# A change to a kernel

A Trainium2 kernel in raw Bass. Each change is traced through the code before it is run; then its result is given, and at the end why.

## The inputs

From the reference program:

~~~python
D_MODEL = 1024
BATCH = 1
SEQ = 512
DEPTH = 1
GRID_W = 64
CTX_LEN = 256
D_MIX = D_MODEL
RET_DIM = 64
RET_WIDTH = D_MIX // 2
RET_HEADS = RET_WIDTH // RET_DIM
RWKV_DIM = 64
RWKV_WIDTH = D_MIX - RET_WIDTH
RWKV_HEADS = RWKV_WIDTH // RWKV_DIM
DECAY_LORA = 64
ICLR_LORA = 64
GATE_LORA = 128
CHUNK = 128
CONV_W = 3
N_EXPERTS = 16
EC_CAPACITY = 2
D_EXPERT = D_MODEL
ROPE_BASE = 10000.0
NORM_EPS = 1e-6
RWKV_GN_EPS = 64e-5
RET_COLS = 5 * RET_WIDTH
RWKV_SPLITS = (RWKV_WIDTH, RWKV_WIDTH, RWKV_WIDTH, DECAY_LORA, DECAY_LORA, ICLR_LORA, GATE_LORA, GATE_LORA)
RWKV_COLS = sum(RWKV_SPLITS)
D_IN = RET_COLS + RWKV_COLS
DEPTH_2 = 2
N_MIXERS = 3
HEAD_DIM = 64
EPS = 1e-6
NEG_INF = -1e30
A_HEADS = D_MODEL // HEAD_DIM
A_WINDOWS = (128, 512, 2048)
A_DILATIONS = (1, 4, 16)
A_GROUPS = len(A_WINDOWS)
ROPE_THETA = 500000.0
ROPE_DIMS = HEAD_DIM // 4
B_CONV_WIDTH = 3
C_Q_HEADS = D_MODEL // HEAD_DIM
C_KV_HEADS = 4
C_THETA = 10000.0
Q_BLOCK = 128
D_FF = 4 * D_MODEL
def setup_inputs(seed=0):
    out = dict(first_inputs(seed))
    for name, value in second_inputs(seed + 1).items():
        if name != "x":
            out[name + "_2"] = value
    return out
def setup_inputs(seed=0):
    import zlib
    import numpy as np
    out = dict(_drawn_inputs(seed))
    spreads = {}
    factors = {'rwkv_lnx_b': 8.0,
     'norm1_2': 2.787,
     'a_q_gain_2': 8.0,
     'a_k_gain_2': 8.0,
     'norm2_2': 3.792}
    for name, (base, spread) in spreads.items():
        noise = np.random.default_rng([zlib.crc32(name.encode()), seed]).standard_normal(out[name].shape)
        drawn = base * np.exp(spread * noise) if base else spread * noise
        out[name] = __import__('jax').numpy.asarray(drawn.astype(out[name].dtype))
    for name, factor in factors.items():
        out[name] = (out[name] * factor).astype(out[name].dtype)
    return out
~~~

## The kernel

This version passes the check below. Parts that the changes do not touch are left out, as marked.

~~~python
from contextlib import ExitStack
import numpy as np
import concourse.bass as bass
from concourse import mybir
F32 = mybir.dt.float32
F32R = mybir.dt.float32r
U32 = mybir.dt.uint32
ALU = mybir.AluOpType
ACT = mybir.ActivationFunctionType
AX = mybir.AxisListType.X
P = 128
D = 1024
KD = D // P
T = 512
TC = 256
TA = T + TC
NT = T // P
NTC = TC // P
HD = 64
CH = 64
# ... lines 21 to 26 left out
RW_W = 512
# ... lines 28 to 33 left out
PW = 256
ROWS = 2
WIDE = 512
HK = KD // 2
HALO = 64
DECAY = float(np.exp(-0.5))
class Buffers:
    pass
class Tally:
    def __init__(self, sem):
        self.sem, self.n = sem, 0
# ... lines 45 to 53 left out
class Stream:
    def __init__(self, nc, slots, lo, hi, full, used, hi_ready, lo_ready):
        self.nc, self.slots, self.lo, self.hi = nc, slots, lo, hi
        self.full, self.used, self.hi_ready, self.lo_ready = full, used, hi_ready, lo_ready
        self.panels, self.landed, self.shape, self.order, self.split = [], [], [], [], []
        self.slot, self.before = [], []
# ... lines 60 to 64 left out
        first = len(self.panels)
# ... lines 66 to 83 left out
    def add(self, *pieces, split=True, row=PW, n_slot=SLOTS):
        self.place(pieces, (pieces[0][0].shape[0] // P, row, sum(src.shape[1] for src, _ in pieces)), split, n_slot)
# ... lines 86 to 88 left out
    def add_matrix(self, w, rows, c0, c1, split=True, n_slot=SLOTS):
        for c in range(c0, c1, PW):
            self.add((w[rows:rows + D, c:min(c + PW, c1)], 0), split=split, n_slot=n_slot)
    def add_wide(self, w, rows, c0, c1):
        for c in range(c0, c1, WIDE):
            for r in range(rows, rows + D, D // 2):
                self.add((w[r:r + D // 2, c:c + WIDE], 0), row=WIDE)
    def view(self, buf, p, used=False):
        k, row, w = self.shape[p]
        v = buf[:, 0:k * row].rearrange("p (k n) -> p k n", k=k)
        return v[:, :, 0:w] if used else v
    def load_until(self, sp, n):
        while self.loaded < len(self.panels) and self.before[self.loaded] < n and self.slot[self.loaded] < self.usable:
            p, s = self.loaded, self.slot[self.loaded]
            if self.before[p] >= 0:
                sp.wait_ge(self.used, self.before[p] + 1)
            for src, c in self.panels[p]:
                if c is None:
                    sp.dma_start(self.slots[s], src).then_inc(self.full[s], 16)
                    continue
                w = src.shape[1]
                sp.dma_start(self.view(self.slots[s], p)[:, :, c:c + w],
                             src.rearrange("(k p) n -> p k n", p=P)).then_inc(self.full[s], 16)
            self.loaded += 1
    def round_until(self, act, n):
        while self.rounded < len(self.split) and self.split[self.rounded] < n:
            q = self.rounded
            p = self.split[q]
            act.wait_ge(self.full[self.slot[p]], self.landed[p])
            if q >= 2:
                act.wait_ge(self.used, self.split[q - 2] + 1)
            self.nc.scalar.copy(self.view(self.hi[:, q % 2], p, True),
                                self.view(self.slots[self.slot[p]], p, True)).then_inc(self.hi_ready, 1)
            self.rounded += 1
    def reduce_until(self, pool, n):
        while self.reduced < len(self.split) and self.split[self.reduced] < n:
            q = self.reduced
            p = self.split[q]
            s = self.slot[p]
            pool.wait_ge(self.hi_ready, q + 1)
            self.nc.gpsimd.tensor_tensor(self.view(self.lo[:, s], p, True), self.view(self.slots[s], p, True),
                                         self.view(self.hi[:, q % 2], p, True).bitcast(F32), ALU.subtract).then_inc(self.lo_ready, 1)
            self.reduced += 1
# ... lines 132 to 136 left out
    def take_split(self, pe):
        p = self.taken
        q = self.order[p]
        pe.wait_ge(self.lo_ready, q + 1)
        self.taken += 1
        return self.view(self.hi[:, q % 2], p), self.view(self.lo[:, self.slot[p]], p)
# ... lines 143 to 147 left out
def dense_half(nc, dst, left, right, r):
    for a, b in ((0, 0), (0, 1), (1, 0)):
        for k in range(HK):
            last = nc.tensor.matmul(dst, left(a, HK * r + k), right(b, k), start=(r + a + b + k == 0),
                                    stop=(r == 1 and a == 1 and k == HK - 1))
    return last
def consts():
# ... lines 155 to 159 left out
    row, column = i[:, None] % CH, i[None, 0:CH]
    low = [np.zeros((P, 2, CH), f) for _ in range(9)]
# ... lines 162 to 213 left out
def param_rows(a):
    rows = [[("c", 8, a["c"]), ("c_ctx", 8, a["c_ctx"]), ("b_mod", 48, a["b_mod"]), ("gains", 32, a["norm_gains"])],
# ... lines 216 to 235 left out
def front(nc, g, a, h_all, h_hi, h_lo):
    sem, st = g.sem, g.stream
    p0, n_panel = st.taken, 2 * D // PW
# ... lines 239 to 243 left out
    copied = sem("params_copied")
# ... lines 245 to 256 left out
    rounded = sem("pre_mix_rounded")
    step = Tally(sem("front_steps"))
    rows = param_rows(a)
# ... lines 260 to 277 left out
        part = [tmp.enter_context(nc.psum_tensor(f"mod_part{i}", [66, P], F32)) for i in range(2)]
        mod_acc = [tmp.enter_context(nc.psum_tensor(f"mod_acc{i}", [P, n_panel, 2], F32)) for i in range(2)]
        acc = [tmp.enter_context(nc.psum_tensor(f"pre_mix_t{i}", [P, T], F32)) for i in range(3)]
# ... lines 281 to 411 left out
class TokenNorm:
    def __init__(self, nc, g, tmp, name, x, banks, gain, permuted, out=None, shift=None, hi=None, lo=None, xn=None, junk=None):
        sb = lambda n, s: tmp.enter_context(nc.sbuf_tensor(name + n, s, F32))
        self.nc, self.g, self.x, self.banks, self.gain, self.shift = nc, g, x, banks, gain, shift
        self.out, self.hi, self.lo = out, hi, lo
# ... lines 417 to 423 left out
        self.rounded = g.sem(name + "_rounded")
# ... lines 425 to 473 left out
class PostNorm:
    def __init__(self, nc, g, tmp, name, col, y, row, banks):
        sb = lambda n, s: tmp.enter_context(nc.sbuf_tensor(name + n, s, F32))
        self.nc, self.g, self.col, self.y, self.row, self.banks = nc, g, col, y, row, banks
        self.diag_ready = g.sem(name + "_diag_ready")
        self.spread = g.sem(name + "_spread")
        self.copied = g.sem(name + "_row_copied")
        self.squared = g.sem(name + "_squares")
        self.taken = g.sem(name + "_taken")
# ... lines 483 to 489 left out
    def spread_out(self, dve):
        self.nc.vector.tensor_tensor(self.diag[:], self.g.ident[:].unsqueeze(1).to_broadcast([P, KD, P]),
                                     self.col.unsqueeze(2).to_broadcast([P, KD, P]), ALU.mult).then_inc(self.diag_ready, 1)
    def rows(self, pe):
        pe.wait_ge(self.diag_ready, 1)
        for h in range(2):
            last = self.nc.tensor.matmul(self.banks[h], self.g.ones[:], self.diag[:, 4 * h:4 * h + 4].rearrange("p k c -> p (k c)"),
                                         start=True, stop=True)
        last.then_inc(self.spread, 1)
# ... lines 499 to 524 left out
    def add(self, dve, j, x, x_ready):
        c = self.rs[:, j:j + 1]
        dve.wait_ge(self.rooted, j + 1)
        self.step.link(dve, self.nc.vector.reciprocal(c, self.rt[:, j:j + 1]))
        dve.wait_ge(self.taken, self.ahead(j, 1) + 1)
        halves = x[:, j].rearrange("p (c t) -> p c t", c=2)
        self.nc.vector.scalar_tensor_tensor(halves, self.y[:, j], c, halves, ALU.mult, ALU.add).then_inc(x_ready, 1)
def retention_inputs(nc, g, hT, q_tok, k_tok, v_tok, gates, rope, loads):
    sem, st = g.sem, g.stream
    p0 = st.taken
    n_panel = RET_COLS // PW
# ... lines 536 to 540 left out
    with ExitStack() as tmp, nc.Block() as block:
        acc = [tmp.enter_context(nc.psum_tensor(f"ret_in{i}", [P, 512], F32)) for i in range(8)]
        prod = [tmp.enter_context(nc.sbuf_tensor(f"ret_rope{i}", [P, NT, RET_H, 32], F32)) for i in range(2)]
        parts = [(q_tok, NT), (k_tok, NTC + NT), (v_tok, NTC + NT)]
# ... lines 545 to 613 left out
    sem = g.sem
# ... lines 615 to 623 left out
        acc = [tmp.enter_context(nc.psum_tensor(f"ret_t{i}", [P, 4, P], F32)) for i in range(2)]
# ... lines 625 to 686 left out
    sem = g.sem
# ... lines 688 to 815 left out
def conv(nc, dve, step, g, idx, out, parts, n=P):
# ... lines 817 to 828 left out
def rwkv_project(nc, g, hT, low, rkv, loads, prep_of):
    sem, st = g.sem, g.stream
    p0 = st.taken
# ... lines 832 to 837 left out
    banks = [(5, 0, 1, 2), (3, 4, 5, 0), (1, 2, 3, 4), (5, 0, 1, 2)]
    convolved = [(0, 6, 12, 12), (15, 18, 30, 30), (30, 33, 45, 45), (45, 48, 60, 60)]
    with ExitStack() as tmp, nc.Block() as block:
        acc = [tmp.enter_context(nc.psum_tensor(f"rw_in{i}", [P, T], F32)) for i in range(6)]
        prep_banks = [tmp.enter_context(nc.psum_tensor(f"rw0_p{i}", [P, T], F32)) for i in range(2)]
# ... lines 843 to 889 left out
        def _(dve):
# ... lines 891 to 896 left out
            def pair(hp):
                v, kv, k, r = (acc[i] for i in banks[hp])
                dve.wait_ge(keyed, hp + 1)
                conv(nc, dve, step, g, 4 + hp, rkv[hp].k, [(k[:], TC, T), (kv[:, 0:TC], 0, TC)])
                conv(nc, dve, step, g, 8 + hp, rkv[hp].v, [(v[:], TC, T), (kv[:, TC:T], 0, TC)])
                dve.wait_ge(st.used, p0 + 2 * hp + 4)
                conv(nc, dve, step, g, hp, rkv[hp].r, [(r[:], 0, T)])
# ... lines 904 to 945 left out
class RwkvPrep:
    def __init__(self, nc, g, hp, f, low, par, restart, temps, banks):
        nm = f"rw{hp}_"
        self.nc, self.g, self.hp, self.f, self.low, self.par, self.restart = nc, g, hp, f, low, par, restart
        self.banks = banks
# ... lines 951 to 1045 left out
    def accumulate(self, dve, d):
# ... lines 1047 to 1056 left out
        V.tensor_tensor(e2, e0, sg, ALU.subtract).then_inc(self.exps_in, 1)
# ... lines 1058 to 1069 left out
    def keep_bonus(self, dve):
        dve.wait_ge(self.sums_done, 2)
        self.nc.vector.tensor_tensor(self.f.bonus, self.banks[0][0][:], self.f.v[:, self.lat], ALU.mult).then_inc(self.bonus_kept, 1)
# ... lines 1073 to 1088 left out
class RwkvOut:
    def __init__(self, nc, g, hp, f, low, par, latT, banks):
        nm = f"rwo{hp}_"
        self.nc, self.g, self.hp, self.f, self.low, self.par, self.latT, self.banks = nc, g, hp, f, low, par, latT, banks
# ... lines 1093 to 1097 left out
        self.square_summed = g.sem(nm + "square_sums")
# ... lines 1099 to 1105 left out
    def load(self, sp):
        sp.dma_start(self.f.g2, self.par.g2_rows[:, :, self.hp * P:(self.hp + 1) * P]).then_inc(self.g2_loaded, 16)
# ... lines 1108 to 1112 left out
    def square_sums(self, pe):
        for d in range(2):
            pe.wait_ge(self.squared, d + 1)
            self.nc.tensor.matmul(self.banks[1][d][:], self.g.headsum[:], self.sq[:, d], start=True, stop=True).then_inc(self.square_summed, 1)
    def gates(self, pe):
        pe.wait_ge(self.g2_loaded, 16)
        for d in range(2):
            if self.shared:
                pe.wait_ge(self.vared, d + 1)
            self.nc.tensor.matmul(self.banks[2][d][:], self.f.g2[:, d], self.low.gl[:, d], start=True, stop=True).then_inc(self.gated, 1)
# ... lines 1123 to 1159 left out
class ModPanels:
    def __init__(self, nc, g, hp, rows, part, banks):
        nm = f"rwm{hp}_"
        self.nc, self.g, self.hp, self.rows = nc, g, hp, rows
        self.n_panel = D // PW
        self.p0 = g.stream.taken
# ... lines 1166 to 1169 left out
        self.part = part[0:98, 0:self.n_panel * HD].rearrange("r (n c) -> r n c", n=self.n_panel)
# ... lines 1171 to 1181 left out
    def keep(self, act):
        act.wait_ge(self.g.stream.used, self.p0 + self.n_panel)
# ... lines 1184 to 1192 left out
    def add(self, dve):
        V, g, hp, step = self.nc.vector, self.g, self.hp, self.step
        dve.wait_ge(self.turned, 1)
        c0 = (2 + hp) * KD
        for ins in mod_add(self.nc, g, c0, self.turn):
            step.mark(ins)
        step.settle(dve)
        gains = lambda i: g.cols[:, g.col["gains"] + i * KD:g.col["gains"] + (i + 1) * KD]
        if hp == 2:
            step.link(dve, V.tensor_scalar(g.ffn_scale[:], g.mod[:, c0:c0 + KD, :], 1.0, None, ALU.add))
# ... lines 1203 to 1209 stand in the diff
    LV = 5
    pe_done = [sem(nm + f"pe_jobs{d}") for d in range(2)]
    dve_done = [sem(nm + f"dve_jobs{d}") for d in range(2)]
    act_done = [sem(nm + f"act_jobs{d}") for d in range(2)]
# ... lines 1214 to 1219 stand in the diff
    states = [f"S{n}" for n in range(1, NB - 1)]
    pe_jobs = ["SB", "SM", "SK", "SR", "KT", "M0", "BT", "AKV", "T1", "M1", "N1", "T2", "M2", "N2", "T3", "M3", "N3", "T4", "AT", "N4",
               "XA", "XV", "ZA", "ZV", "YA", "YV", "G", "H", "RP"] + states + ["Y"]
    dve_jobs = ["SB", "SM", "SK", "SR", "M1", "N1", "M2", "N2", "M3", "N3", "N4", "XV", "ZV", "YA", "YV", "G", "H", "RP"] + ["S0"] + states
    act_jobs = ["KT", "M0", "BT", "AKV", "T1", "T2", "T3", "T4", "AT", "XA", "ZA", "Y"]
    with ExitStack() as tmp, nc.Block() as block:
        b_ = lambda n, s=NB: [tmp.enter_context(nc.sbuf_tensor(f"{nm}{n}{d}", [P, s, CH], F32)) for d in range(2)]
# ... lines 1227 to 1233 stand in the diff
            x = spare[:, at:at + slots * CH].rearrange("p (s t) -> p s t", t=CH)
            at += slots * CH
            return x
        both = [carve(2 * NB).rearrange("p (s h) t -> p s h t", h=2) for _ in range(2)]
        M, MT = ([both[d][:, :, i] for d in range(2)] for i in range(2))
# ... lines 1239 to 1241 left out
        XA, XV = AT, E0
        At, GT, H, Rp, S = M, both, AK, WV, E1
        E = [E0, E1]
        bank = [tmp.enter_context(nc.psum_tensor(f"{nm}q{r}", [P, 2, T], F32)) for r in range(3)]
        prep_banks = [tmp.enter_context(nc.psum_tensor(f"{nm}p{b}", [P, T], F32)) for b in range(2)]
        prep = prep_of([prep_banks] * 4) if prep_of else None
        out = out_of([prep_banks] * 3) if out_of else None
        st, p0 = g.stream, g.stream.taken
# ... lines 1250 to 1252 left out
        mods = ModPanels(nc, g, hp, Kt[0][0:66].rearrange("r s t -> r (s t)")[:, 0:T].rearrange("r (n c) -> r n c", c=P), bank[region["S1", 1]][:, 1], prep_banks)
# ... lines 1254 to 1256 left out
        part = lambda d, name, n=NB // 2: bank[region[name, d]][:, :, 0:n * CH].rearrange("p b (s t) -> p b s t", t=CH)
# ... lines 1258 to 1285 left out
        def _(pe):
            mm = nc.tensor.matmul
            dve = lambda d, job: pe.wait_ge(dve_done[d], dve_jobs.index(job) + 1)
            act = lambda d, job: pe.wait_ge(act_done[d], act_jobs.index(job) + 1)
# ... lines 1290 to 1475 left out
        def _(dve):
# ... lines 1477 to 1479 left out
            def run(name, d):
                own = lambda job: dve.wait_ge(dve_done[d], dve_jobs.index(job) + 1)
# ... lines 1482 to 1497 left out
                elif name[0] in "MN":
                    lv = int(name[1])
                    buf = M if name[0] == "M" else MT
# ... lines 1501 to 1504 left out
                elif name in ("YA", "YV"):
                    own("XV")
                    buf = XA if name == "YA" else XV
# ... lines 1508 to 1552 left out
        def _(act):
# ... lines 1554 to 1568 left out
            nc.scalar.copy(two_banks(Vt[:]), part(0, "V")).then_inc(v_turned, 1)
            for job in act_jobs[1:]:
                for d in range(2):
                    run(job, d)
                if prep and job == "M0":
                    prep.sigmoid(act, 1)
                elif prep and job == "BT":
                    prep.sigmoid(act, 2)
                elif prep and job == "T1":
# ... lines 1578 to 1583 stand in the diff
                    out.squares(act)
                    out.root(act)
                if job == "ZA":
                    for d in range(2):
                        for h, after in ((0, "XA"), (1, "YV")):
                            act.wait_ge(pe_done[d], pe_jobs.index(after) + 1)
                            zero = g.ident[head(1 - h), chunk(h)].unsqueeze(1).to_broadcast([HD, NB, CH])
                            nc.scalar.copy(GT[d][head(1 - h), :, h], zero).then_inc(zeroed, 1)
                    mods.keep(act)
        @block.gpsimd
        def _(pool):
            for lv in range(1, LV + 1):
                for d in range(2):
# ... lines 1597 to 1599 left out
                        pool.wait_ge(pe_done[d], pe_jobs.index(f"T{lv - 2}") + 1)
                    nc.gpsimd.tensor_tensor(E[lv % 2][d][:], AT[d][:], tri[:, 2 + lv, d].unsqueeze(1).to_broadcast([P, NB, CH]),
                                            ALU.mult).then_inc(pool_done[d], 1)
# ... lines 1603 to 1636 stand in the diff
            out.variance(dve)
            for i in range(7):
                out.finish(dve, i)
def project_rows(nc, g, name, part, x, norm_of, x_after=None, xn=None, junk=None, begun=None):
    st = g.stream
    first = 1 if begun else 0
    p0 = st.taken - first
    n_panel = 2 * D // WIDE
    filled = g.sem(name + "_filled")
    added = g.sem(name + "_first_half_added")
    with ExitStack() as tmp, nc.Block() as block:
        acc = list(begun or [])
        acc += [tmp.enter_context(nc.psum_tensor(f"{name}_o{i}", [P, WIDE], F32)) for i in range(len(acc), 2 * NT)]
        acc = [b if len(b.shape) == 2 else b[:].rearrange("p j t -> p (j t)") for b in acc]
# ... lines 1651 to 1680 left out
        def _(dve):
# ... lines 1682 to 1696 left out
                if c == 0:
                    last.then_inc(added, 1)
            norm.mean(dve, NT - 1)
# ... lines 1700 to 1719 stand in the diff
            for dst, src in x_loads:
                sp.dma_start(dst, src).then_inc(x_loaded, 16)
            for dst, src in loads:
                sp.dma_start(dst, src).then_inc(tables_loaded, 16)
            st.load_until(sp, p0 + n_panel)
# ... lines 1725 to 1758 stand in the diff
                        if j:
                            norm.root(act, j - 1)
                        norm.square(act, j)
            norm.root(act, NT - 1)
        @block.gpsimd
        def _(pool):
# ... lines 1765 to 1774 stand in the diff
                    if c:
                        post.mean(dve, j)
                    post.take(dve, j, c, acc[NT * c + j][:])
                    if c:
                        if j:
                            norm.mean(dve, j - 1)
                        if j == 0:
                            dve.wait_ge(x_loaded, 16 * len(x_loads))
# ... lines 1783 to 1789 left out
def router(nc, g, h2T, w_r, pick, tokrow, tokcol, xsT, selT, h2, sel):
    sem = g.sem
# ... lines 1792 to 1809 left out
    with ExitStack() as tmp, nc.Block() as block:
        sb = lambda n, s, dt=F32: tmp.enter_context(nc.sbuf_tensor("router_" + n, s, dt))
# ... lines 1812 to 1814 left out
        rows = sb("logit_rows", [E_N, T])
# ... lines 1816 to 1819 left out
        bank = [tmp.enter_context(nc.psum_tensor(f"router_b{i}", [P, 512], F32)) for i in range(8)]
# ... lines 1821 to 1872 left out
        def _(act):
            def round_tokens(i):
                act.wait_ge(tok_turned, i + 1)
                nc.scalar.copy(by_row(h2[0], i), from_turn(i)).then_inc(tok_rounded, 1)
# ... lines 1877 to 1882 left out
            for k in range(KD):
                act.wait_ge(gathered, k + 1)
                nc.scalar.copy(xsT[:, k, 0:512], bank[4 + k % 4][:]).then_inc(stored, 1)
        @block.vector
        def _(dve):
            V = nc.vector
            spread_out = lambda x: x.unsqueeze(2).to_broadcast([P, NT, E_N])
            def reduce_tokens(i):
                dve.wait_ge(tok_rounded, i + 1)
                V.tensor_tensor(by_row(h2[1], i), from_turn(i), by_row(h2[0], i).bitcast(F32), ALU.subtract).then_inc(tok_ready, 1)
# ... lines 1893 to 1895 left out
            V.tensor_copy(rows[:], turn[0:E_N, :]).then_inc(logits_kept, 1)
            dve.wait_ge(logits_turned, 1)
            step.link(dve, V.tensor_reduce(red[:, 0], half(logit), AX, ALU.max))
            V.tensor_tensor(aff[:], half(logit), spread_out(red[:, 0]), ALU.subtract).then_inc(maxed, 1)
# ... lines 1900 to 1902 left out
            V.tensor_tensor(aff[:], aff[:], spread_out(red[:, 1]), ALU.mult).then_inc(aff_ready, 1)
# ... lines 1904 to 1945 left out
    for first, units in ((0, (("down", 2), ("gate_up", 8), ("gate_up", 9), ("down", 3))),
                         (2, (("gate_up", 10), ("gate_up", 11), ("down", 4), ("gate_up", 12))),
                         (4, (("gate_up", 14), ("gate_up", 15), ("down", 6), ("down", 7)))):
# ... lines 1949 to 1951 left out
def experts(nc, g, xsT, ye, selT, h2, sel):
    sem, st = g.sem, g.stream
    p0 = st.taken
# ... lines 1955 to 1957 left out
    copied = sem("moe_gate_up_copied")
# ... lines 1959 to 1966 left out
    with ExitStack() as tmp, nc.Block() as block:
# ... lines 1968 to 1970 left out
        acc = [[tmp.enter_context(nc.psum_tensor(f"moe_gu{i}{h}", [P, 512], F32)) for h in range(2)] for i in range(2)]
# ... lines 1972 to 1984 left out
        def _(pe):
            last_turned = -1
            def early(t, i):
                if i >= len(steps[t]):
                    return
                first, n = steps[t][i]
# ... lines 1991 to 2110 left out
def scatter(nc, g, xsT, ye, selT, x, post_of, norm_of):
    st = g.stream
    summed = g.sem("moe_summed")
    with ExitStack() as tmp, nc.Block() as block:
        acc = [tmp.enter_context(nc.psum_tensor(f"moe_s{i}", [P, 512], F32)) for i in range(4)]
        banks = [tmp.enter_context(nc.psum_tensor(f"moe_n{i}", [P, 512], F32))[:] for i in range(4)]
        norm = norm_of(tmp, banks)
        post = post_of(tmp, banks[0:2])
        post.ahead = lambda j, c: 2 * j + c
# ... lines 2120 to 2171 left out
PER_GROUP = 6 * NT
# ... lines 2173 to 2184 left out
def dilated(nc, g, f, groups, acc, spill, tables, restore, moves, num, md, o_tok, o_hi, o_lo):
    sem, st = g.sem, g.stream
    p0 = st.taken
# ... lines 2188 to 2201 left out
    copied = sem("a_turned_copied")
# ... lines 2203 to 2219 left out
        n, hp, i, s = units[u]
        return range(2 * i, 2 * i + 2) if is_near(n) else range(NT)
    with ExitStack() as tmp, nc.Block() as block:
# ... lines 2223 to 2230 left out
        low, den = md[:, :, :, 0], md[:, :, :, 1]
# ... lines 2232 to 2252 left out
        def _(pe):
# ... lines 2254 to 2294 left out
            def score(u):
# ... lines 2296 to 2301 left out
                for i, j in enumerate(tiles(u)):
                    first = j * P if near else HALO + j * P
# ... lines 2304 to 2382 left out
        def _(act):
# ... lines 2384 to 2424 left out
            def copy(u, e):
                n = 2 * u + e
                act.wait_ge(turned, n + 1)
                if n >= 2:
                    act.wait_ge(applied, n - 1)
                nc.scalar.copy(f.pT[e][:], tp[:]).then_inc(copied, 1)
# ... lines 2431 to 2474 left out
        def _(dve):
# ... lines 2476 to 2507 left out
            def scale(i, h=slice(0, GH)):
# ... lines 2509 to 2519 left out
                if n_head == GH:
                    rows = x.rearrange("p j (h d) -> p (j h) d", d=HD)
# ... lines 2522 to 2664 left out
def norm_slots(i):
    first = PER_GROUP * (i // 2) + 8 * (i % 2 + 1)
# ... lines 2667 to 2677 left out
def mlp(nc, g, nm, yT, x, norm_of=None, store=None):
    sem, st = g.sem, g.stream
    p0 = st.taken
# ... lines 2681 to 2684 left out
    rounded = sem(nm + "_rounded")
# ... lines 2686 to 2688 left out
    with ExitStack() as tmp, nc.Block() as block:
# ... lines 2690 to 2694 left out
        acc = [tmp.enter_context(nc.psum_tensor(f"{nm}_o{i}", [P, WIDE], F32)) for i in range(NT)]
# ... lines 2696 to 2734 left out
        def _(act):
            st.round_until(act, p0 + 2)
            for t, (kind, q, n) in enumerate(order):
# ... lines 2738 to 2740 left out
                if kind == 1:
# ... lines 2742 to 2747 left out
                    nc.scalar.copy(hid_hi[:, q % 2, c], hid[:, q % 2, c]).then_inc(rounded, 1)
# ... lines 2749 to 2758 left out
        def _(dve):
            V = nc.vector
            for t, (kind, q, n) in enumerate(order):
                i = NP * q + n
                if kind == 1:
# ... lines 2764 to 2769 left out
                    dve.wait_ge(rounded, i + 1)
                    V.tensor_tensor(hid_parts[1][:, q % 2, c], hid[:, q % 2, c], hid_hi[:, q % 2, c].bitcast(F32), ALU.subtract).then_inc(hidden, 1)
# ... lines 2772 to 2795 left out
def gated_conv(nc, g, yT, z_hi, z_lo):
    sem, st = g.sem, g.stream
    p0 = st.taken
    emptied = sem("gc_emptied")
    copied = sem("gc_b_c_copied")
    rounded = sem("gc_rounded")
    step = Tally(sem("gc_steps"))
    n_chunk = D // PW
    with ExitStack() as tmp, nc.Block() as block:
# ... lines 2805 to 2808 left out
        acc = [[tmp.enter_context(nc.psum_tensor(f"gc_o{s}{i}", [P, T], F32)) for i in range(2)] for s in range(3)]
# ... lines 2810 to 2813 left out
        def _(pe):
            for n in range(3 * n_chunk):
                c, part = n // 3, n % 3
                w = st.take_split(pe)
                if c:
                    if part < 2:
                        pe.wait_ge(copied, 2 * (c - 1) + part + 1)
# ... lines 2821 to 2829 left out
        def _(act):
            def split(c):
                act.wait_ge(emptied, c + 1)
                nc.scalar.copy(z_hi[:, 2 * c:2 * c + 2], z[:, c % 2]).then_inc(rounded, 1)
            st.round_until(act, p0 + 2)
            for c in range(n_chunk):
                for part in range(2):
# ... lines 2837 to 2842 left out
                    last.then_inc(copied, 1)
# ... lines 2844 to 2848 left out
        def _(dve):
            V = nc.vector
            tap = lambda t, k: g.cols[:, g.col["b_conv"] + KD * t + k:g.col["b_conv"] + KD * t + k + 1]
            def lower(c):
                dve.wait_ge(rounded, c + 1)
                V.tensor_tensor(z_lo[:, 2 * c:2 * c + 2], z[:, c % 2], z_hi[:, 2 * c:2 * c + 2].bitcast(F32), ALU.subtract)
            for c in range(n_chunk):
# ... lines 2856 to 2858 left out
                dve.wait_ge(copied, 2 * c + 2)
# ... lines 2860 to 2878 left out
def program(nc, a, out):
    with ExitStack() as ctx:
        g = Buffers()
        g.sb = lambda n, s, dt=F32: ctx.enter_context(nc.sbuf_tensor(n, s, dt))
        g.sb_in = lambda stack, n, s, dt=F32: stack.enter_context(nc.sbuf_tensor(n, s, dt))
        g.passing = []
        def sem(name):
            g.passing.append(nc.alloc_semaphore(name=name))
            return g.passing[-1]
# ... lines 2888 to 2891 left out
        def twin(name, shape, dtype, side="left"):
            size = 4 * int(np.prod(shape[1:]))
            return nc.alloc_sbuf_tensor_at(name, shape, dtype, offset=nc.sbuf_base - size if side == "left" else nc.sbuf_top)
        g.twin = twin
        g.sem = sem
# ... lines 2897 to 2904 left out
        g.post = g.sb("post_gains", [P, 2, KD])
# ... lines 2906 to 2913 left out
        g.weight_spare = g.twin("weight_hi_spare", [P, 2 * KD * PW], F32)
# ... lines 2915 to 2918 left out
        st.add_wide(w, 0, 0, 3 * RET_W)
# ... lines 2920 to 2923 left out
        for hp in range(4):
            st.add((w[:, r0 + 1024 + hp * P:r0 + 1024 + (hp + 1) * P], 0), n_slot=3)
# ... lines 2926 to 2932 stand in the diff
                st.add_rows(a["w_gate"][e], i)
                st.add_rows(a["w_up"][e], i)
# ... lines 2935 to 2962 left out
        with ExitStack() as first:
            latT = g.sb_in(first, "latT", [P, KD, T])
            lat_lo = g.twin("latT_lo", [P, KD, T], F32R)
            with ExitStack() as mix:
# ... lines 2967 to 2971 left out
                with ExitStack() as ret:
# ... lines 2973 to 2989 left out
                        retention_states(nc, g, q_tok, k_tok, v_tok, qT, kT, states, fade, hop)
                    retention(nc, g, qT, kT, v_tok, gates, states, near, reach, latT)
# ... lines 2992 to 3008 stand in the diff
                    f.A, f.Bh, f.Kh, f.Y = A, Bh, Kh, Y
                    f.pc, f.pm, f.pn, f.pe, f.carry = small[hp % 2]
                    f.r, f.k, f.v = rkv[hp].r, rkv[hp].k, rkv[hp].v[:]
                    f.g2 = rkv[hp].rk[:, 2 * T:2 * T + 2 * P].rearrange("p (d c) -> p d c", d=2)
                    if hp == 0:
                        f.R, f.bonus, f.less, f.terms = R[:], bonus[:], Kh[:, 0], Bh[:, 0, 0:T]
# ... lines 3015 to 3022 left out
                rwkv_project(nc, g, hT, low, rkv, [(tri[:], a["c_tri"]), (par.w2[:], a["rwkv_w2"]), (par.a2[0:64, :], a["rwkv_a2"]),
                                                   (restart[:], a["c_restart"])],
                             lambda banks: RwkvPrep(nc, g, 0, fs[0], low, par, restart, temps, banks))
            par.g2_rows = a["rwkv_g2"].rearrange("d p n -> p d n")
            temps = in_rows(g.ring[:, 2:SLOTS].rearrange("p s n -> p (s n)"), 8)
            for hp in range(4):
# ... lines 3029 to 3038 stand in the diff
            x_spare = g.twin("x_spare", [P, 2, NT, D // 2], F32)
            lat_hi = g.sb_in(first, "latT_hi", [P, KD, T], F32R)
            lat_spare = g.twin("latT_hi_spare", [P, KD, T], F32)
            halves = lambda x: [x[:, 4 * i:4 * i + 4, :].rearrange("p k t -> p (k t)") for i in range(2)]
            st.slots[SLOTS:] = [g.weight_spare[:, i * KD * PW:(i + 1) * KD * PW] for i in range(2)] + halves(latT) + halves(lat_spare)
            by_token = lambda x: x.rearrange("(p j) d -> p j d", j=NT)
            with ExitStack() as moe:
                xsT = g.sb_in(moe, "moe_xsT", [P, KD, E_N * CAP])
                selT = g.sb_in(moe, "moe_selT", [P, E_N // 2, T])
                with ExitStack() as tmp:
                    right = lambda n, shape: tmp.enter_context(nc.sbuf_tensor(n, shape, F32, side="right"))
                    w_r = right("w_router", [P, KD, E_N])
                    pick = right("pick", [E_N, E_N, P])
                    tokrow = right("tokrow", [P, T])
                    tokcol = right("tokcol", [P, NT])
                    h2T = latT
                    with ExitStack() as head:
                        mix = xsT[:, 0:NT].rearrange("p j (c t) -> p j c t", c=2)
                        row = g.sb_in(head, "post_mix_row", [P, D])
# ... lines 3058 to 3066 stand in the diff
                    ye.append(g.sb_in(moe, "moe_ye1", [P, E_N // 4, D]))
                    sel = g.twin("router_sel", [P, NT, E_N * CAP], F32R)
                    router(nc, g, h2T, w_r, pick, tokrow, tokcol, xsT, selT, h2, sel)
                experts(nc, g, xsT, ye, selT, h2, sel)
                row = g.sb_in(moe, "post_ffn_row", [P, D])
                def normed(name, gain, layer, permuted):
                    c0 = g.col[gain] + KD * layer
                    return lambda t, banks, **spare: TokenNorm(nc, g, t, name, x, banks, lambda k: g.cols[:, c0 + k:c0 + k + 1], permuted,
                                                               hi=lat_hi, lo=lat_lo, **spare)
# ... lines 3076 to 3082 left out
            with ExitStack() as att:
# ... lines 3084 to 3111 left out
                for j, lo, hi, first in ((0, 0, HALO, T - HALO), (0, HALO, P, 0), (1, 0, P, HALO), (2, 0, P, HALO + P), (3, 0, P, HALO + 2 * P)):
                    rows = slice(first // NT, (first + hi - lo) // NT)
# ... lines 3114 to 3123 left out
                banks = [att.enter_context(nc.psum_tensor(f"a_o{i}", [P, NT, P], F32)) for i in range(NT)]
# ... lines 3125 to 3166 left out
~~~

## The check

Each version is built for the chip and then run in the instruction-level simulator with its race detector on. The run must end, and the outputs must be finite and agree with the reference within bounds. A version can fail by a data race, a semaphore race, a deadlock, NaN or inf, wrong values, a read of memory that it has not written, or a refusal by the build. The simulator fills memory that was never written with NaN and refuses most reads of bytes that still belong to an earlier tile.

## Change 1, to the kernel above

~~~diff
--- before.py
+++ after.py
@@ -1203,7 +1203,7 @@
             step.mark(V.tensor_tensor(g.ffn_scale[:], g.ffn_scale[:], gains(2).unsqueeze(2).to_broadcast([P, KD, 2]), ALU.mult))
         elif hp in (0, 3):
             step.mark(V.tensor_tensor(g.post[:, hp // 3], g.mod[:, c0:c0 + KD, 0], gains(1 + 2 * (hp // 3)), ALU.mult))
-def rwkv_scan(nc, g, hp, f, tri, prep_of, out_of):
+def rwkv_scan(nc, g, hp, f, tri, prep_of, out_of, spare, mixed):
     sem = g.sem
     nm = f"rws{hp}_"
     NB, NL = TA // CH, T // CH
@@ -1214,6 +1214,7 @@
     pool_done = [sem(nm + f"masks{d}") for d in range(2)]
     v_placed = sem(nm + "v_placed")
     v_turned = sem(nm + "v_turned")
+    mixed_rounded = sem(nm + "mixed_rounded")
     zeroed = sem(nm + "other_heads_zeroed")
     step = Tally(sem(nm + "steps"))
     order = [list(range(NB)), list(range(NBC - 1, -1, -1)) + list(range(NB - 1, NBC - 1, -1))]
@@ -1227,7 +1228,6 @@
         AT, AK, E1, E0, WV, Kt = (b_(n) for n in ("AT", "AK", "E1", "E0", "WV", "Kt"))
         RB = b_("RB", NL)
         Vt = tmp.enter_context(nc.sbuf_tensor(nm + "Vt", [P, NB, CH], F32))
-        spare = g.weight_spare[:]
         at = 0
         def carve(slots):
             nonlocal at
@@ -1578,6 +1578,11 @@
                     prep.root(act)
                 elif prep and job == "T2":
                     prep.exps(act, 0)
+                elif mixed and job == "T2":
+                    st.round_until(act, p0 + mods.n_panel + 1)
+                    x, hi, lo = mixed
+                    for k in range(HK):
+                        nc.scalar.copy(hi[:, k], x[:, k]).then_inc(mixed_rounded, 1)
                 elif prep and job == "AT":
                     prep.exps(act, 1)
                 if out and job == "ZA":
@@ -1603,34 +1608,48 @@
                 if prep and lv == 4:
                     pool.wait_ge(pe_done[0], pe_jobs.index("KT") + 1)
                     prep.scale_keys(pool, 0)
+            if mixed:
+                st.reduce_until(pool, p0 + mods.n_panel + 1)
+                x, hi, lo = mixed
+                for k in range(HK):
+                    pool.wait_ge(mixed_rounded, k + 1)
+                    nc.gpsimd.tensor_tensor(lo[:, k], x[:, k], hi[:, k].bitcast(F32), ALU.subtract)
             if prep:
                 pool.wait_ge(pe_done[0], pe_jobs.index("AT") + 1)
                 prep.scale_normed(pool, 0)
                 pool.wait_ge(pe_done[1], pe_jobs.index("AT") + 1)
                 prep.scale_keys(pool, 1)
                 prep.scale_normed(pool, 1)
-def rwkv_out(nc, g, hp, f, low, par, latT):
+def rwkv_out(nc, g, hp, f, low, par, latT, part, begun):
     st = g.stream
+    p0 = st.taken
     with ExitStack() as tmp, nc.Block() as block:
-        acc = [tmp.enter_context(nc.psum_tensor(f"rwo{hp}_p{i}", [P, T], F32)) for i in range(6)]
-        out = RwkvOut(nc, g, hp, f, low, par, latT, [acc[2 * i:2 * i + 2] for i in range(3)])
+        acc = [tmp.enter_context(nc.psum_tensor(f"rwo{hp}_p{i}", [P, T], F32)) for i in range(4)]
+        out = RwkvOut(nc, g, hp, f, low, par, latT, [acc[0:2], acc[2:4], acc[0:2]])
         @block.sync
         def _(sp):
             out.load(sp)
-            st.load_until(sp, st.taken)
+            st.load_until(sp, p0 + 1)
         @block.gpsimd
         def _(pool):
-            st.reduce_until(pool, st.taken + 2)
+            st.reduce_until(pool, p0 + 2)
         @block.tensor
         def _(pe):
+            def tile(j):
+                return dense_half(nc, begun[j][:], lambda a, k: part(a, k)[:, j * P:(j + 1) * P], lambda b, k: w[b][:, k, :], 0)
             out.sums(pe)
+            w = st.take_split(pe)
+            tile(0)
+            out.square_sums(pe)
+            tile(1)
             out.gates(pe)
-            out.square_sums(pe)
+            tile(2)
+            tile(3).then_inc(st.used, 1)
         @block.scalar
         def _(act):
             out.squares(act)
+            st.round_until(act, p0 + 2)
             out.root(act)
-            st.round_until(act, st.taken + 2)
         @block.vector
         def _(dve):
             out.centre(dve)
@@ -1700,20 +1719,19 @@
             norm.scale(dve, NT - 1)
             for k in range(KD):
                 norm.lower(dve, k)
-def project_mixed(nc, g, name, xT, hi, lo, x, x_loads, loads, post_of, norm_of):
+def project_mixed(nc, g, name, xT, part, x, x_loads, loads, post_of, norm_of, begun):
     st = g.stream
-    p0 = st.taken
+    p0 = st.taken - 1
     n_panel = 2 * D // WIDE
     filled = g.sem(name + "_filled")
     rounded = g.sem(name + "_rounded")
     reduced = g.sem(name + "_reduced")
     x_loaded = g.sem(name + "_x_loaded")
     tables_loaded = g.sem(name + "_tables_loaded")
-    parts = (hi, lo)
     with ExitStack() as tmp, nc.Block() as block:
-        acc = [tmp.enter_context(nc.psum_tensor(f"{name}_o{i}", [P, WIDE], F32)) for i in range(2 * NT)]
+        acc = begun + [tmp.enter_context(nc.psum_tensor(f"{name}_o{i}", [P, WIDE], F32)) for i in range(NT, 2 * NT)]
         norm = norm_of(tmp, [b[:] for b in acc[0:4]])
-        post = post_of(tmp, [b[:] for b in acc[4:6]])
+        post = post_of(tmp, [b[:] for b in acc[6:8]])
         post.ahead = lambda j, c: NT * c + j
         @block.sync
         def _(sp):
@@ -1725,34 +1743,33 @@
             sp.wait_ge(tables_loaded, 16 * len(loads))
         @block.tensor
         def _(pe):
-            for n in range(n_panel):
+            for n in range(1, n_panel):
                 w = st.take_split(pe)
-                if n < 2:
-                    pe.wait_ge(reduced, HK * (n + 1))
-                elif n == 2:
-                    pe.wait_ge(post.copied, 1)
+                if n == 2:
+                    pe.wait_ge(reduced, HK)
                 for j in range(NT):
-                    last = dense_half(nc, acc[NT * (n // 2) + j][:], lambda a, k: parts[a][:, k, j * P:(j + 1) * P],
-                                      lambda b, k: w[b][:, k, :], n % 2)
-                    if n % 2 and j + 1 < NT:
+                    if n == 1 and j == 1:
+                        post.rows(pe)
+                    elif n == 1 and j == 2:
+                        pe.wait_ge(post.copied, 1)
+                    last = dense_half(nc, acc[NT * (n % 2) + j][:], lambda a, k: part(a, k)[:, j * P:(j + 1) * P],
+                                      lambda b, k: w[b][:, k, :], n // 2)
+                    if n >= 2 and j + 1 < NT:
                         last.then_inc(filled, 1)
                 last.then_inc(st.used, 1)
-                if n == 0:
-                    post.rows(pe)
             pe.wait_ge(post.taken, NT)
             norm.turn(pe)
         @block.scalar
         def _(act):
-            st.round_until(act, p0 + 1)
-            for k in range(KD):
-                nc.scalar.copy(hi[:, k], xT[:, k]).then_inc(rounded, 1)
+            for k in range(HK, KD):
+                nc.scalar.copy(part(0, k), xT[:, k]).then_inc(rounded, 1)
             st.round_until(act, p0 + n_panel)
             for c in range(2):
                 for j in range(NT):
                     if j + 1 < NT:
                         act.wait_ge(filled, (NT - 1) * c + j + 1)
                     else:
-                        act.wait_ge(st.used, p0 + 2 * c + 2)
+                        act.wait_ge(st.used, p0 + 3 + c)
                     post.square(act, j, c, acc[NT * c + j][:])
                     if c:
                         post.root(act, j)
@@ -1765,10 +1782,10 @@
             st.reduce_until(pool, p0 + n_panel)
         @block.vector
         def _(dve):
-            for k in range(KD):
-                dve.wait_ge(rounded, k + 1)
-                nc.vector.tensor_tensor(lo[:, k], xT[:, k], hi[:, k].bitcast(F32), ALU.subtract).then_inc(reduced, 1)
             post.spread_out(dve)
+            for k in range(HK, KD):
+                dve.wait_ge(rounded, k - HK + 1)
+                nc.vector.tensor_tensor(part(1, k), xT[:, k], part(0, k).bitcast(F32), ALU.subtract).then_inc(reduced, 1)
             post.copy_rows(dve)
             for c in range(2):
                 for j in range(NT):
@@ -2926,7 +2943,9 @@
             st.add((w[:, r0 + hp * P:r0 + (hp + 1) * P], 0), (w[:, r0 + 512 + hp * P:r0 + 512 + (hp + 1) * P], P), n_slot=3)
         st.add_matrix(a["w_mod"], 0, 2 * D, 6 * D - D // 2, split=False, n_slot=2)
         st.add_matrix(a["w_mod"], 0, 6 * D - D // 2, 6 * D, split=False)
-        st.add_wide(a["w_out"], 0, 0, D)
+        for r in range(0, D, D // 2):
+            for c in range(0, D, WIDE):
+                st.add((a["w_out"][r:r + D // 2, c:c + WIDE], 0), row=WIDE)
         st.add_slots([None] * 4, [lasting(f"slot{s}_full") for s in range(SLOTS, SLOTS + 4)])
         def add_gate_up(e):
             for i in range(KD // ROWS):
@@ -2992,17 +3011,22 @@
                 retire()
                 rw = first.enter_context(ExitStack())
                 buf = lambda stack, n, shape: g.sb_in(stack, "rw_" + n, [P] + shape)
-                low, par, f = Buffers(), Buffers(), Buffers()
-                low.wl, low.al, low.gl = buf(rw, "wl", [TA]), buf(rw, "al", [TA]), buf(rw, "gl", [2, T])
-                par.w2, par.a2 = buf(rw, "w2", [RW_W]), buf(rw, "a2", [RW_W])
-                tri = buf(rw, "tri", [9, 2, CH])
-                restart = buf(rw, "restart", [TA])
+                low, par = Buffers(), Buffers()
                 rkv = [Buffers() for _ in range(4)]
-                for hp in range(4):
+                def pair(hp):
                     rkv[hp].rk, rkv[hp].v = buf(rw, f"rk{hp}", [T + TA]), buf(rw, f"v{hp}", [TA])
                     rkv[hp].r, rkv[hp].k = rkv[hp].rk[:, 0:T], rkv[hp].rk[:, T:T + TA]
+                low.gl, Y = buf(rw, "gl", [2, T]), buf(rw, "Y", [2, T])
+                pair(3)
+                low.wl, low.al, par.w2 = buf(rw, "wl", [TA]), buf(rw, "al", [TA]), buf(rw, "w2", [RW_W])
+                ret_hi = g.twin("latT_hi_ret", [P, HK, T], F32R)
+                R, bonus, par.a2 = buf(rw, "R", [2, T]), buf(rw, "bonus", [T]), buf(rw, "a2", [RW_W])
+                pair(0)
+                last_spare = g.twin("rw_last_spare", [P, 2 * KD * PW], F32)
+                pair(1)
+                pair(2)
+                tri, restart = buf(rw, "tri", [9, 2, CH]), buf(rw, "restart", [TA])
                 A, Bh, Kh = (buf(rw, n, [2, TA]) for n in ("A", "Bh", "Kh"))
-                R, Y, bonus = buf(rw, "R", [2, T]), buf(rw, "Y", [2, T]), buf(rw, "bonus", [T])
                 small = [[buf(rw, f"{n}{i}", [2, TA // CH]) for n in ("pc", "pm", "pn", "pe", "carry")] for i in range(2)]
                 fs = [Buffers() for _ in range(4)]
                 for hp, f in enumerate(fs):
@@ -3029,10 +3053,13 @@
                 prep_of = lambda banks: RwkvPrep(nc, g, hp + 1, fs[hp + 1], low, par, restart, temps, banks)
                 out_of = lambda banks: RwkvOut(nc, g, hp - 1, fs[hp - 1], low, par, latT, banks)
                 st.usable = 2 if hp < 3 else SLOTS
-                rwkv_scan(nc, g, hp, fs[hp], tri, prep_of if hp < 3 else None, out_of if hp else None)
+                rwkv_scan(nc, g, hp, fs[hp], tri, prep_of if hp < 3 else None, out_of if hp else None,
+                          g.weight_spare[:] if hp < 3 else last_spare[:], (latT, ret_hi, lat_lo) if hp == 3 else None)
                 if hp % 2:
                     retire()
-            rwkv_out(nc, g, 3, fs[3], low, par, latT)
+            mixing = first.enter_context(ExitStack())
+            banks = [mixing.enter_context(nc.psum_tensor(f"w_out_o{i}", [P, WIDE], F32)) for i in range(NT)]
+            rwkv_out(nc, g, 3, fs[3], low, par, latT, lambda i, k: (ret_hi, lat_lo)[i][:, k], banks)
             retire()
             rw.close()
             x = g.sb_in(first, "x", [P, NT, D])
@@ -3058,9 +3085,10 @@
                         pre_ffn = lambda t, banks: TokenNorm(nc, g, t, "pre_ffn", x, banks, lambda k: g.ffn_scale[:, k, 0:1], False, out=h2T,
                                                              shift=lambda k: g.mod[:, 3 * KD + k, 0:1])
                         post_mix = lambda t, banks: PostNorm(nc, g, t, "post_mix", g.post[:, 0], mix, row, banks)
-                        project_mixed(nc, g, "w_out", latT[:], lat_hi[:], lat_lo[:], x, [(x[:], by_token(a["x"]))],
+                        project_mixed(nc, g, "w_out", latT[:], lambda i, k: (lat_lo if i else ret_hi if k < HK else lat_hi)[:, k], x, [(x[:], by_token(a["x"]))],
                                       [(w_r[:], a["w_router"].rearrange("(k p) e -> p k e", p=P)), (pick[:], a["c_pick"]),
-                                       (tokrow[:], a["c_tokrow"]), (tokcol[:], a["c_tokcol"])], post_mix, pre_ffn)
+                                       (tokrow[:], a["c_tokrow"]), (tokcol[:], a["c_tokcol"])], post_mix, pre_ffn, banks)
+                    mixing.close()
                     retire()
                     ye = [g.sb_in(moe, "moe_ye0", [P, E_N // 4, D])]
                     h2 = [lat_hi[:].rearrange("p (j c) t -> p j (c t)", j=NT), g.twin("router_h2_lo", [P, NT, D], F32R)]
~~~

### Trace

1. Hunks in the diff's order.
   - `rwkv_scan`: new `spare`, `mixed`, and semaphore `mixed_rounded`. Scratch for `carve` comes from the argument.
   - Scan's scalar and gpsimd queues: round and reduce one more panel, then copy `hi[:, k]` and subtract into `lo[:, k]`, k = 0..3.
   - `rwkv_out`: four own PSUM banks, `gates` after `square_sums` and in `acc[0:2]`, plus four `tile(j)` into `begun[j]`.
   - `project_mixed`: starts at panel 1, takes `begun` as acc[0:4], post banks acc[6:8], rounds only k = 4..7.
   - `w_out` panels reordered, r outer and c inner.
   - `program`: `rw` buffers reordered, twins `ret_hi` and `last_spare`, stack `mixing` with 4 banks.

2. Does `ret_hi` overlay live data? `twin` places at `nc.sbuf_base - size`. Its size is 4·HK·T = 4·4·512 = 8192 bytes. Allocated just before are wl (768·4 = 3072), al (3072) and w2 (512·4 = 2048), which sum to 8192. So it covers exactly those three. They are inputs of `RwkvPrep`; `prep_of if hp < 3 else None` ends prep in the scan of hp = 2. Writes to `ret_hi` occur only where `mixed` is set, at hp = 3, a later Block. `RwkvOut` shows `self.low.gl`, which lies elsewhere. Closed as far as printed lines go.

3. Does `last_spare` overlay live data? Its size is 4·2·8·256 = 16384 bytes. Before it stand R 4096, bonus 2048, a2 2048, rk0 (512+768)·4 = 5120, v0 3072: total 16384. R and bonus are given to `fs[0]`, `if hp == 0`. a2 belongs to prep. `fs[0].g2` lies in rk0 and is loaded by `out_of` of hp − 1 = 0, in scan 1. The placing of R and bonus for the later pairs is left out; nothing printed puts those of pairs 2 or 3 in pair 0. Scan 3 thus carves dead bytes.

4. Why must scan 3 leave `weight_spare`? `round_until` writes `hi[:, q % 2]`, which `weight_spare` overlays. With `last_spare[:]` at hp = 3 there is no clash, and the earlier scans are earlier Blocks.

5. Does `ret_hi` survive until `project_mixed`? After `rw.close()`, x takes 4·4·1024 = 16384 bytes from the rw base. The first rw buffers are gl 4096, Y 4096 and pair(3) 5120 + 3072, total 16384. So x ends exactly where `ret_hi` begins, and `lat_hi` (16384 bytes) begins there too. `ret_hi` is therefore `lat_hi[:, 0:4]`; the scalar copies write `lat_hi[:, 4:8]` only. The x DMA touches gl, Y and pair 3, finished by then. The bytes for k < 4 were written through the twin in scan 3, so they are initialised.

6. `lat_lo` overlays latT itself (16384 bytes, twin immediately after latT). In scan 3 the gpsimd subtract is in place: out `lo[:, k]`, in `x[:, k]`. The scalar copy reads `x[:, k]` first, and `pool.wait_ge(mixed_rounded, k + 1)` orders it: first k = 0 waits 1, last k = 3 waits 4. Could `out.finish` of pair 2 touch these slices? RET_WIDTH = 512 gives retention chunks 0..3; the RWKV heads take the rest, though the writing line is left out. GpSimd reads and writes SBUF only here, which the Trainium skill's PSUM page requires.

7. Can the scalar queue hang at T2? `st.round_until(act, p0 + 5)` waits for panel p0+4 in its slot. The loader's scan call is left out. `load_until` admits a panel whose slot's previous owner is below n. hp = 3 has `usable = SLOTS`, and the last two mod panels and the first w_out panel use all SLOTS. The temporaries `ring[:, 2:SLOTS]` hold eight rows; if each is TA long, 24 KiB, that is three 8 KiB slots, enough for these three panels without waiting on a panel of this scan. The `used` wait is on `split[q - 2]`, an rwkv projection panel already consumed. No cycle appears from printed lines.
   On gpsimd the new work follows the mask loop, so masks are not delayed by it.

8. `rwkv_out`, PE: sums to acc[0:2], take_split (lo_ready came in scan 3), tile(0), square_sums to acc[2:4], tile(1), gates to acc[0:2]. Does gates overwrite sums before `centre` has read them? PE passed `self.squared` ≥ 2 in `square_sums`, and the squares follow centring. In the scan, where all three groups share `prep_banks`, that same wait already releases banks[0] for `square_sums`. So even if `self.shared` is computed by list identity and turns out false, ordering holds. If true, `vared` comes from DVE variance, which precedes `finish` and needs only square sums: no cycle.

9. Scalar in `rwkv_out`: squares, round panel p0+1, root. The round waits on a load and on an old `used`. The sync queue's `load_until(sp, p0 + 1)` may wait for `used` p0+1, given by `tile(3).then_inc(st.used, 1)`; it is last there. No cycle.

10. Banks: rwkv_out holds 4 + 4 = 8; project_mixed holds 4 `begun` + 4 new (i = 4..7) = 8, with distinct names. `mixing.close()` precedes the router's eight.

11. Accumulation. Panel order is now (r0,c0), (r0,c1), (r1,c0), (r1,c1). In project_mixed n = 1: acc[4+j], r = 0; n = 2: acc[j], r = 1; n = 3: acc[4+j], r = 1. `start=(r + a + b + k == 0)` fires once per bank, in `tile(j)` for acc[0:4] and at n = 1 for acc[4:8]. At r = 1 no start is set, so the matmul adds where `has_written` is set; the Trainium skill's PSUM page says bits persist. No other group lands in acc[0:4] between.

12. Post rows use acc[6:8]. At n = 1, j = 1 `post.rows(pe)` writes them; j = 2 waits `post.copied` before acc[6]'s start matmul. DVE reaches `copy_rows` after spread_out and four `rounded` waits, fed by scalar copies with no PE dependency. Closed. At n = 2, `reduced ≥ 4` covers lo and, through `rounded`, hi for k = 4..7.

13. Counts. p0 = taken − 1. `used` is p0+1 after rwkv_out, p0+2 after n = 1, p0+3 after n = 2, p0+4 after n = 3. Scalar waits `p0 + 3 + c`: right for c = 0 and 1. `filled` gets 3 increments at n = 2, 3 at n = 3: waits 1..3 and 4..6. Rounding panel 2 waits panel 0 used; panel 3 waits p0+2, which n = 1 supplies after the DVE copy. No deadlock. `norm.turn` into acc[0:4] waits `post.taken ≥ NT`, all four c = 0 takes.

14. Space: the rw allocations are the same set, the twins add nothing. One more semaphore per scan, retired every second scan; that total cannot be formed.

15. Forecast: the riskiest access is the read of `ret_hi` under x and lat_hi after `rw.close()`; the byte sums of step 5 close it (16384, then 8192). Residual doubt is in the left-out slot placing and buffers of pairs 1 to 3. No printed line fails, so a pass is expected.

Verdict before the run: it passes the check (chance of passing: 82 in 100).

### Result

The version passed the check. It also gave the right result on a Trainium2 chip.

## Why change 1 passed

A near version read memory that it had not written, or went out of bounds:

~~~text
RuntimeError: Attempt to read data for sbuf tensor latT_hi (id: 157) accessed memory that's potentially conflicting with
  - latT_hi_ret_1782 (line 2912, 
~~~

From that version to this one:

~~~diff
--- before.py
+++ after.py
@@ -1720,5 +1720,5 @@
             for k in range(KD):
                 norm.lower(dve, k)
-def project_mixed(nc, g, name, xT, hi, lo, x, x_loads, loads, post_of, norm_of, begun):
+def project_mixed(nc, g, name, xT, part, x, x_loads, loads, post_of, norm_of, begun):
     st = g.stream
     p0 = st.taken - 1
@@ -1729,5 +1729,4 @@
     x_loaded = g.sem(name + "_x_loaded")
     tables_loaded = g.sem(name + "_tables_loaded")
-    parts = (hi, lo)
     with ExitStack() as tmp, nc.Block() as block:
         acc = begun + [tmp.enter_context(nc.psum_tensor(f"{name}_o{i}", [P, WIDE], F32)) for i in range(NT, 2 * NT)]
@@ -1754,5 +1753,5 @@
                     elif n == 1 and j == 2:
                         pe.wait_ge(post.copied, 1)
-                    last = dense_half(nc, acc[NT * (n % 2) + j][:], lambda a, k: parts[a][:, k, j * P:(j + 1) * P],
+                    last = dense_half(nc, acc[NT * (n % 2) + j][:], lambda a, k: part(a, k)[:, j * P:(j + 1) * P],
                                       lambda b, k: w[b][:, k, :], n // 2)
                     if n >= 2 and j + 1 < NT:
@@ -1764,5 +1763,5 @@
         def _(act):
             for k in range(HK, KD):
-                nc.scalar.copy(hi[:, k], xT[:, k]).then_inc(rounded, 1)
+                nc.scalar.copy(part(0, k), xT[:, k]).then_inc(rounded, 1)
             st.round_until(act, p0 + n_panel)
             for c in range(2):
@@ -1787,5 +1786,5 @@
             for k in range(HK, KD):
                 dve.wait_ge(rounded, k - HK + 1)
-                nc.vector.tensor_tensor(lo[:, k], xT[:, k], hi[:, k].bitcast(F32), ALU.subtract).then_inc(reduced, 1)
+                nc.vector.tensor_tensor(part(1, k), xT[:, k], part(0, k).bitcast(F32), ALU.subtract).then_inc(reduced, 1)
             post.copy_rows(dve)
             for c in range(2):
@@ -3087,5 +3086,5 @@
                                                              shift=lambda k: g.mod[:, 3 * KD + k, 0:1])
                         post_mix = lambda t, banks: PostNorm(nc, g, t, "post_mix", g.post[:, 0], mix, row, banks)
-                        project_mixed(nc, g, "w_out", latT[:], lat_hi[:], lat_lo[:], x, [(x[:], by_token(a["x"]))],
+                        project_mixed(nc, g, "w_out", latT[:], lambda i, k: (lat_lo if i else ret_hi if k < HK else lat_hi)[:, k], x, [(x[:], by_token(a["x"]))],
                                       [(w_r[:], a["w_router"].rearrange("(k p) e -> p k e", p=P)), (pick[:], a["c_pick"]),
                                        (tokrow[:], a["c_tokrow"]), (tokcol[:], a["c_tokcol"])], post_mix, pre_ffn, banks)
~~~

The place most likely to break is the read of the rounded rows k < 4 after `rw.close()`. They are written in the scan of hp = 3 as `nc.scalar.copy(hi[:, k], x[:, k])`, with `hi` being `ret_hi`, a twin of 4·4·512 = 8192 bytes over wl, al and w2. Later `lat_hi` is allocated 16384 bytes above the base where x begins; gl, Y and pair(3) also fill 16384, so `ret_hi` lies on the first half of `lat_hi`.

The bytes are right under either name, but the checker follows the name that wrote them. The near version read `parts[a][:, k, ...]` with `parts = (hi, lo)`, so rows k < 4 went through `lat_hi`; its message says a read of `latT_hi` meets memory conflicting with `latT_hi_ret`. The passing version keeps it right with `(lat_lo if i else ret_hi if k < HK else lat_hi)[:, k]`: k = 0..3 are read as `ret_hi`, k = 4..7 are written and read as `lat_hi`. The lower parts have one name, `lat_lo`, throughout.

The rule, that in the simulator most reads must use the tensor that wrote the bytes, comes from the check's text and the message. On the chip this version gave the right result.

The trace in hindsight. Step 5 decided it by the overlay sums, 16384 then 8192, but closed with "The bytes for k < 4 were written through the twin in scan 3, so they are initialised", which would also have cleared the near version. It never quoted the selection `ret_hi if k < HK else lat_hi`, which keeps the names apart. Steps 3, 6, 7 and 8 rested partly on left-out lines: bonus and R of later pairs, where `finish` writes, the scan's loader, `self.shared`. The pass settles these for the simulator's run, and the chip run gave the right result.

To carry over. When a change writes part of a buffer early through an overlaid tensor, check that every later read of those bytes uses the tensor that wrote them, besides checking that the addresses agree.
